# A change to a kernel

A Trainium2 kernel in Tile. Each change is traced through the code before it is run; then its result is given, and at the end why.

## The inputs

From the reference program:

~~~python
D_MODEL = 1024
BATCH = 1
SEQ = 256
DEPTH = 2
SSD_HEADS = 16
SSD_HEAD_DIM = 64
SSD_WIDTH = SSD_HEADS * SSD_HEAD_DIM
SSD_GROUPS = 4
SSD_STATE = 128
CONV_K = 4
SSD_CHUNK = 128
CONV_DIM = SSD_WIDTH + 2 * SSD_GROUPS * SSD_STATE
ATT_HEADS = 16
ATT_HEAD_DIM = 64
ATT_WIDTH = ATT_HEADS * ATT_HEAD_DIM
ATT_BRANCHES = ((128, 1), (512, 4), (2048, 16))
BAND_BLOCK = 128
MIX_WIDTH = SSD_WIDTH + ATT_WIDTH
IN_PROJ = SSD_WIDTH + CONV_DIM + SSD_HEADS + 3 * ATT_WIDTH
D_FF = 2816
EPS = 1e-6
kernel_name = "hymba_ssd_dilated_macaron"
_drawn_inputs = setup_inputs
def setup_inputs(seed: int = 0) -> dict:
    key = jax.random.key(seed)
    ks = jax.random.split(key, 24)
    f = jnp.float32
    def normal(k, shape, scale):
        return jax.random.normal(k, shape, f) * scale
    def gain(k, shape):
        return 1.0 + 0.02 * jax.random.normal(k, shape, f)
    dt = jnp.exp(jax.random.uniform(ks[10], (DEPTH, SSD_HEADS), f)
                 * (math.log(0.1) - math.log(0.001)) + math.log(0.001))
    return {
        "x": jax.random.normal(ks[0], (BATCH, SEQ, D_MODEL), f),
        "ffn1_norm": gain(ks[1], (DEPTH, D_MODEL)),
        "ffn1_w_gate": normal(ks[2], (DEPTH, D_MODEL, D_FF), D_MODEL ** -0.5),
        "ffn1_w_up": normal(ks[3], (DEPTH, D_MODEL, D_FF), D_MODEL ** -0.5),
        "ffn1_w_down": normal(ks[4], (DEPTH, D_FF, D_MODEL), D_FF ** -0.5),
        "mix_norm": gain(ks[5], (DEPTH, D_MODEL)),
        "w_in": normal(ks[6], (DEPTH, D_MODEL, IN_PROJ), D_MODEL ** -0.5),
        "conv_w": normal(ks[7], (DEPTH, CONV_K, CONV_DIM), CONV_K ** -0.5),
        "conv_b": normal(ks[8], (DEPTH, CONV_DIM), 0.02),
        "dt_bias": dt + jnp.log(-jnp.expm1(-dt)),
        "a_log": jnp.log(jax.random.uniform(ks[11], (DEPTH, SSD_HEADS), f, 1.0, 16.0)),
        "d_skip": gain(ks[12], (DEPTH, SSD_HEADS)),
        "ssd_norm": gain(ks[13], (DEPTH, SSD_WIDTH)),
        "q_norm": gain(ks[14], (DEPTH, ATT_HEAD_DIM)),
        "k_norm": gain(ks[15], (DEPTH, ATT_HEAD_DIM)),
        "w_out": normal(ks[16], (DEPTH, MIX_WIDTH, D_MODEL), MIX_WIDTH ** -0.5),
        "ffn2_norm": gain(ks[17], (DEPTH, D_MODEL)),
        "ffn2_w_gate": normal(ks[18], (DEPTH, D_MODEL, D_FF), D_MODEL ** -0.5),
        "ffn2_w_up": normal(ks[19], (DEPTH, D_MODEL, D_FF), D_MODEL ** -0.5),
        "ffn2_w_down": normal(ks[20], (DEPTH, D_FF, D_MODEL), D_FF ** -0.5),
    }
def setup_inputs(seed=0):
    import zlib
    import numpy as np
    out = dict(_drawn_inputs(seed))
    spreads = {}
    factors = {'ffn1_norm': 3.906,
     'd_skip': 32.189,
     'ssd_norm': 12.201,
     'q_norm': 29.007,
     'k_norm': 28.73,
     'ffn2_norm': 5.934,
     'conv_b': 3.195,
     'a_log': 2.781}
    for name, (base, spread) in spreads.items():
        noise = np.random.default_rng([zlib.crc32(name.encode()), seed]).standard_normal(out[name].shape)
        drawn = base * np.exp(spread * noise) if base else spread * noise
        out[name] = __import__('jax').numpy.asarray(drawn.astype(out[name].dtype))
    for name, factor in factors.items():
        out[name] = (out[name] * factor).astype(out[name].dtype)
    return out
~~~

## The kernel

This version passes the check below.

~~~python
from contextlib import ExitStack, nullcontext
import concourse.bass as bass
import concourse.tile as tile
from concourse import mybir
from concourse._compat import with_exitstack
F32 = mybir.dt.float32
F32R = mybir.dt.float32r
BF16 = mybir.dt.bfloat16
I32 = mybir.dt.int32
AF = mybir.ActivationFunctionType
OP = mybir.AluOpType
AX = mybir.AxisListType
PSUM = bass.MemoryType.PSUM
DEPTH = 2
D = 1024
KT = D // 128
FF = 2816
FT = FF // 128
NH = 16
E = 64
G = 4
W_BUFS = 4
HMAX = 1088
EPS = 1e-6
RSQRT_SEED = 0x5F3759DF
RSQRT_C = (1.8759771596373107, -1.2508363206084185, 0.37486048818084644)
TR_POS = 2
QKV_ORDER = ((0, 0), (0, 1), (0, 2), (1, 0), (1, 1), (1, 2))
FFN_SLOTS = "f" * 10 + "m" * 7 + "eeee" + "m"
RING = 5
HOLD = True
LAG = 2
PAIR_LAG = (1, 4, 2)
URGENT = 300
AHEAD = 100
TAIL = (6, 6, 6)
XBC_ORDER = (4, 5, 6, 7, 0, 1, 2, 3)
OUT_SLOTS = "m" * 8 + "o" * 8
PAIR_GAP = (5, 4)
@with_exitstack
def tile_hybrid_trunk(ctx: ExitStack, tc: tile.TileContext, x, w_ffn_in, w_ffn_down, w_z, w_dtz,
                      w_xbc, w_qkv, w_out, norms, conv_wb, head_par, qk_norm, consts, out):
    nc = tc.nc
    vec, act, pool, pe = nc.vector, nc.scalar, nc.gpsimd, nc.tensor
    cst = ctx.enter_context(tc.tile_pool(name="cst", bufs=1))
    wp = ctx.enter_context(tc.tile_pool(name="wp", bufs=W_BUFS))
    hp = ctx.enter_context(tc.tile_pool(name="hp", bufs=1))
    big = ctx.enter_context(tc.tile_pool(name="big", bufs=1))
    wk = ctx.enter_context(tc.tile_pool(name="wk", bufs=2))
    sm = ctx.enter_context(tc.tile_pool(name="sm", bufs=1))
    ps = ctx.enter_context(tc.tile_pool(name="ps", bufs=4, space=PSUM))
    pt = ctx.enter_context(tc.tile_pool(name="pt", bufs=2, space=PSUM))
    xs = [cst.tile([128, D], F32, name=f"x{t}") for t in range(2)]
    for b in range(2):
        nc.sync.dma_start(xs[0][:, b * 512:(b + 1) * 512], x[0, 0:128, b * 512:(b + 1) * 512])
    first_c = cst.tile([128, 128 + DEPTH * 2 * KT], F32, name="first_c")
    nc.scalar.dma_start(first_c, consts[:, 0:128 + DEPTH * 2 * KT])
    ident = first_c[:, 0:128]
    wcol = first_c[:, 128:].rearrange("p (l f k) -> p l f k", l=DEPTH, f=2)
    cc = cst.tile([128, 640], F32, name="cc")
    tri, low, amask = cc[:, 0:128], cc[:, 128:256], cc[:, 256:640]
    low_r = cst.tile([128, 128], F32R, name="low_r")
    hpar = cst.tile([128, DEPTH, 3, NH], F32, name="hpar")
    cw = cst.tile([128, DEPTH, 16, 5], F32, name="cw")
    qkw = cst.tile([128, DEPTH, 2], F32, name="qkw")
    def small_params():
        nc.sync.dma_start(cc, consts[:, 128 + DEPTH * 2 * KT:])
        nc.sync.dma_start(hpar, bass.AP(tensor=head_par.tensor, offset=head_par.offset,
                                        ap=[[0, 128], [3 * NH, DEPTH], [NH, 3], [1, NH]]))
        nc.sync.dma_start(cw, conv_wb)
        nc.sync.dma_start(qkw, qk_norm)
        pool.tensor_scalar(qkw[:, :, 0], qkw[:, :, 0], 0.125, None, op0=OP.mult)
        pool.tensor_copy(low_r, low)
    PIECES = []
    for layer in range(DEPTH):
        def ffn_pieces(f):
            for j in range(FF // 256):
                for a in range(2):
                    PIECES.append((w_ffn_in[layer, f, j, a], 2048, "ff"))
            for j in range(FT // 2):
                PIECES.append((w_ffn_down[layer, f, j], 2048, FFN_SLOTS[2 * j:2 * j + 2] if f == 0 else "ff"))
        ffn_pieces(0)
        PIECES.append((w_dtz[layer], 2176, "mm"))
        for j in (2, 0, 1):
            PIECES.append((w_z[layer, j], 2048, "mm"))
        for j in XBC_ORDER:
            PIECES.append((w_xbc[layer, j], 2048, "mm"))
        for b, i in QKV_ORDER:
            for k in range(2):
                PIECES.append((w_qkv[layer, i, b, k], 2048, "mm"))
        for j in range(8):
            PIECES.append((w_out[layer, j], 2048, OUT_SLOTS[2 * j:2 * j + 2]))
        ffn_pieces(1)
    guard = {}
    def behind(engine):
        return tc.issue_after(guard[engine].ins) if engine in guard else nullcontext()
    class Stream:
        def __init__(self):
            self.piece = 0
            self.sub = 0
            self.w = []
            self.ready = []
            self.dmas = 0
            self.free = {f"r{i}": -1 for i in range(RING)}
            self.free.update({f"e{i}": -1 for i in range(4)})
            self.now = 0
            self.hold = False
        def fetch(self):
            while self.dmas < min(2 * len(PIECES), 2 * self.piece + self.sub + W_BUFS):
                ap, n, _ = PIECES[self.dmas // 2]
                s, i = n // 2, self.dmas % 2
                w = wp.tile([128, HMAX], F32, tag="w", name="w")
                nc.sync.dma_start(w[:, :s], ap[:, i * s:(i + 1) * s])
                self.w.append(w)
                self.dmas += 1
                if self.dmas == 2:
                    nc.sync.dma_start(xs[1], x[0, 128:256, :])
        def pump(self, halves=2 * len(PIECES)):
            while 2 * self.piece + self.sub < halves and not self.hold:
                self.fetch()
                _, n, kind = PIECES[self.piece]
                s = n // 2
                kind = kind[self.sub]
                ok = [k for k, v in self.free.items() if v is not None and v < self.now
                      and not (k[0] == "e" and kind == "m") and not (k[0] == "r" and kind == "e")]
                if not ok:
                    return
                slot = min(ok, key=lambda k: (k[0] == "r") if kind == "o" else self.free[k])
                self.free[slot] = None
                if slot[0] == "r":
                    h = hp.tile([128, HMAX], F32R, tag=slot + "h", name="wh")[:, :s]
                    l = hp.tile([128, HMAX], F32R, tag=slot + "l", name="wl")[:, :s]
                else:
                    e = wk.tile([128, 2, 1024], F32R, tag=slot, name="we", bufs=1)
                    h, l = e[:, 0, :], e[:, 1, :]
                src = self.w[2 * self.piece + self.sub][:, :s]
                with behind("act"):
                    self.high = act.copy(h, src)
                with behind("vec"):
                    self.low = vec.tensor_tensor(l, src, h.bitcast(F32), op=OP.subtract)
                self.ready.append((h, l, slot))
                self.sub += 1
                if self.sub == 2:
                    self.sub = 0
                    self.piece += 1
        def take(self):
            if not self.ready:
                assert not self.hold
                self.pump()
            return self.ready.pop(0)
        def done(self, half):
            self.free[half[2]] = self.now
    st = Stream()
    threads = []
    events = set()
    def spawn(gen, delay=0):
        threads.append([delay, gen])
    def tick():
        st.now += 1
        st.pump()
        for th in list(threads):
            if th[0] > 0:
                th[0] -= 1
                continue
            try:
                th[0] = (next(th[1]) or 1) - 1
            except StopIteration:
                threads.remove(th)
    def until(*evs):
        while not all(e in events for e in evs):
            assert threads
            tick()
    def after(*evs):
        while not all(e in events for e in evs):
            yield 1
    def split(h_out, l_out, src):
        copy = act.copy(h_out, src)
        return copy, vec.tensor_tensor(l_out, src, h_out.bitcast(F32), op=OP.subtract)
    def rsqrt(v, shape, v2=None):
        m = sm.tile(shape, F32, tag="rs_m", name="rs_m", bufs=2)
        y = sm.tile(shape, F32, tag="rs_y", name="rs_y", bufs=2)
        a = sm.tile(shape, F32, tag="rs_a", name="rs_a", bufs=2)
        if v2 is None:
            vec.tensor_scalar(m, v, EPS, None, op0=OP.add)
        else:
            vec.scalar_tensor_tensor(m, v, EPS, v2, op0=OP.add, op1=OP.add)
        vec.tensor_scalar(a.bitcast(I32), m.bitcast(I32), 1, None, op0=OP.logical_shift_right)
        vec.tensor_scalar(y.bitcast(I32), a.bitcast(I32), -1, RSQRT_SEED, op0=OP.mult, op1=OP.add)
        vec.tensor_tensor(a, y, y, op=OP.mult)
        vec.tensor_tensor(a, a, m, op=OP.mult)
        b = sm.tile(shape, F32, tag="rs_b", name="rs_b", bufs=2)
        vec.tensor_scalar(b, a, RSQRT_C[2], RSQRT_C[1], op0=OP.mult, op1=OP.add)
        vec.tensor_tensor(b, b, a, op=OP.mult)
        vec.scalar_tensor_tensor(y, b, RSQRT_C[0], y, op0=OP.add, op1=OP.mult)
        vec.tensor_tensor(a, y, y, op=OP.mult)
        vec.scalar_tensor_tensor(a, a, -0.5, m, op0=OP.mult, op1=OP.mult)
        vec.scalar_tensor_tensor(y, a, 1.5, y, op0=OP.add, op1=OP.mult)
        return y
    def norm_weight(layer, which, queue=nc.gpsimd):
        t = wk.tile([128, D], F32, tag="nw", name="nw", bufs=1)
        row = norms[layer, which]
        queue.dma_start(t, bass.AP(tensor=row.tensor, offset=row.offset, ap=[[0, 128], [1, D]]))
        return t
    def tok(t):
        return slice(t * 128, (t + 1) * 128)
    def mm3(o, ah, al, bh, bl, first, last):
        pe.matmul(o, ah, bh, start=first, stop=False)
        pe.matmul(o, ah, bl, start=False, stop=False)
        guard["pe"] = pe.matmul(o, al, bh, start=False, stop=last)
    def urgent(f):
        def g(*a, **k):
            with tc.high_priority(offset=URGENT):
                return f(*a, **k)
        return g
    def transpose_norm(t, xn, xT):
        for b in range(2):
            p = pt.tile([128, 4, 128], F32, tag="tr", name="tr")
            for i in range(4):
                k = 4 * b + i
                pe.transpose(p[:, i, :], xn[:, k * 128:(k + 1) * 128], ident)
            guard["act"], guard["vec"] = urgent(split)(xT[0][:, 4 * b:4 * b + 4, tok(t)], xT[1][:, 4 * b:4 * b + 4, tok(t)], p)
    def transpose_raw(t, w, xT, between=None):
        for b in range(2):
            p = pt.tile([128, 4, 128], F32, tag="tr", name="tr")
            for i in range(4):
                k = 4 * b + i
                pe.transpose(p[:, i, :], xs[t][:, k * 128:(k + 1) * 128], ident)
            kb = slice(4 * b, 4 * b + 4)
            with tc.high_priority(offset=URGENT):
                if b:
                    guard["vec"] = vec.tensor_tensor(xT[0][:, kb, tok(t)], p,
                                                     w[:, kb, None].to_broadcast([128, 4, 128]), op=OP.mult)
                else:
                    for i in range(4):
                        guard["act"] = act.activation(xT[0][:, i, tok(t)], p[:, i, :], AF.Copy, scale=w[:, i:i + 1])
            hold = tc.issue_after(between().ins) if between and b else nullcontext()
            with tc.high_priority(offset=URGENT), hold:
                for i in range(4):
                    k = 4 * b + i
                    guard["vec"] = vec.scalar_tensor_tensor(xT[1][:, k, tok(t)], p[:, i, :], w[:, k:k + 1],
                                                            xT[0][:, k, tok(t)].bitcast(F32),
                                                            op0=OP.mult, op1=OP.subtract)
    @urgent
    def residual(t, acc, scale):
        for b in range(2):
            n = slice(b * 512, (b + 1) * 512)
            vec.scalar_tensor_tensor(xs[t][:, n], acc[t][b], scale, xs[t][:, n], op0=OP.mult, op1=OP.add)
    def squares(t, ss):
        xn = wk.tile([128, D], F32, tag="xn", name="xn")
        for b in range(2):
            n = slice(b * 512, (b + 1) * 512)
            act.activation(xn[:, n], xs[t][:, n], AF.Square, scale=1.0 / 32, accum_out=ss[:, b, t:t + 1])
    def xT_tiles():
        return (big.tile([128, KT, 256], F32R, tag="xTh", name="xTh"),
                big.tile([128, KT, 256], F32R, tag="xTl", name="xTl"))
    @urgent
    def normed(t, wB, acc=None, scale=None):
        xn = wk.tile([128, D], F32, tag="xn", name="xn")
        ss = sm.tile([128, 2], F32, tag="ss", name="ss", bufs=2)
        for b in range(2):
            n = slice(b * 512, (b + 1) * 512)
            if acc is not None:
                vec.scalar_tensor_tensor(xs[t][:, n], acc[t][b], scale, xs[t][:, n], op0=OP.mult, op1=OP.add)
            if wB is None:
                nc.sync.dma_start(out[0, t * 128:(t + 1) * 128, n], xs[t][:, n])
            else:
                sq = act.activation(xn[:, n], xs[t][:, n], AF.Square, scale=1.0 / 32, accum_out=ss[:, b:b + 1])
                if b:
                    guard["act"] = sq
        if wB is None:
            return None
        r = rsqrt(ss[:, 0:1], [128, 1], ss[:, 1:2])
        for b in range(2):
            n = slice(b * 512, (b + 1) * 512)
            guard["vec"] = vec.scalar_tensor_tensor(xn[:, n], xs[t][:, n], r, wB[:, n], op0=OP.mult, op1=OP.mult)
        return xn
    def mm_pair(name, n):
        return [ps.tile([128, 512], F32, tag="mm", name=f"{name}{i}")[:, :n] for i in range(2)]
    def unit_first(n, xT, t, halves, o, low_last=False):
        kper = KT // len(halves)
        last = []
        for a, hf in enumerate(halves):
            if low_last:
                for i, (p, q) in enumerate(((0, 0), (1, 0), (0, 1))):
                    for k in range(kper):
                        kk = kper * a + k
                        guard["pe"] = pe.matmul(o, xT[p][:, kk, tok(t)], hf[q][:, k * n:(k + 1) * n],
                                                start=kk == 0 and i == 0, stop=kk == KT - 1 and i == 2)
            for k in range(0 if low_last else kper):
                c = slice(k * n, (k + 1) * n)
                kk = kper * a + k
                mm3(o, xT[0][:, kk, tok(t)], xT[1][:, kk, tok(t)], hf[0][:, c], hf[1][:, c],
                    kk == 0, kk == 7)
            last.append(guard["pe"])
            if t:
                st.done(hf)
            tick()
        return last
    def unit_tok(n, kper, xT, o):
        for a in range(KT // kper):
            hf = st.take()
            for t in range(2):
                for k in range(kper):
                    c = slice(k * n, (k + 1) * n)
                    kk = kper * a + k
                    mm3(o[t], xT[0][:, kk, tok(t)], xT[1][:, kk, tok(t)], hf[0][:, c], hf[1][:, c],
                        kk == 0, kk == KT - 1)
                if t:
                    st.done(hf)
                tick()
    def unit_ch(xT, o):
        for a in range(2):
            hf = st.take()
            for i in range(2):
                for k in range(4):
                    c = slice(k * 256 + 128 * i, k * 256 + 128 * i + 128)
                    kk = 4 * a + k
                    mm3(o[i], hf[0][:, c], hf[1][:, c], xT[0][:, kk, :], xT[1][:, kk, :],
                        kk == 0, kk == KT - 1)
                if i:
                    st.done(hf)
                tick()
    def project_out(nk, yT, tail, scale, norm, need=None):
        wB = None
        acc = [mm_pair(f"acc{t}", 512) for t in range(2)]
        def step(k, t, b, hf):
            n = slice(b * 512, (b + 1) * 512)
            yh, yl = [a[:, 0, tok(t)] for a in yT(k)]
            mm3(acc[t][b], yh, yl, hf[0][:, n], hf[1][:, n], k == 0, k == nk - 1)
        for k in range(0, nk - tail, 2):
            hf = [st.take(), st.take()] if k + 1 < nk - tail else [st.take()]
            if need:
                until(need(k + len(hf) - 1))
            for t in range(2):
                for i, h in enumerate(hf):
                    for b in range(2):
                        step(k + i, t, b, h)
                    if t:
                        st.done(h)
                    tick()
            if wB is None and k >= nk // 2 and norm is not None and norm[1] == 1:
                wB = norm_weight(*norm)
        late = [(k, st.take()) for k in range(nk - tail, nk)]
        if need:
            until(need(nk - 1))
        st.hold = HOLD and norm is not None
        for b in range(2):
            for i, (k, h) in enumerate(late):
                step(k, 0, b, h)
                if i % 2:
                    tick()
        xT = xT_tiles() if norm is not None else None
        raw = norm is not None and norm[1] != 1
        if raw:
            w = wcol[:, norm[0], norm[1] // 2, :]
            ss = sm.tile([128, 2, 2], F32, tag="ss2", name="ss2")
            residual(0, acc, scale)
            squares(0, ss)
        else:
            xn = normed(0, wB, acc, scale)
        for b in range(2):
            for i, (k, h) in enumerate(late):
                if b and i == tail - TR_POS and xT:
                    if raw:
                        transpose_raw(0, w, xT)
                    else:
                        transpose_norm(0, xn, xT)
                step(k, 1, b, h)
                if b:
                    st.done(h)
                if i % 2:
                    tick()
        if raw:
            residual(1, acc, scale)
            squares(1, ss)
            xn = (urgent(rsqrt)(ss[:, 0, :], [128, 2], ss[:, 1, :]), w)
        else:
            xn = normed(1, wB, acc, scale)
        st.hold = False
        return xT, xn
    def ffn(layer, f, xT, xn, norm, tail):
        hA = [big.tile([128, 16, 256], F32R, tag=f"yA{i}", name=f"hA{i}") for i in range(2)]
        hB = [big.tile([128, FT - 16, 256], F32R, tag=f"yB{i}", name=f"hB{i}") for i in range(2)]
        def hT(k, n=1):
            return [a[:, k:k + n, :] for a in hA] if k < 16 else [b[:, k - 16:k - 16 + n, :] for b in hB]
        def rest(j, h):
            yield 4
            p = pt.tile([128, 2, 256], F32, tag="tr", name="tr")
            for i in range(2):
                for t in range(2):
                    pe.transpose(p[:, i, tok(t)], h[:, t, i * 128:(i + 1) * 128], ident)
            split(*hT(2 * j, 2), p)
        r, w = xn
        def gated(p, sg, h, t):
            act.activation(sg[:, t, :], p[:, 0:256], AF.Silu, scale=r[:, t:t + 1])
            vec.scalar_tensor_tensor(h[:, t, :], p[:, 256:512], r[:, t:t + 1], sg[:, t, :],
                                     op0=OP.mult, op1=OP.mult)
        for j in range(FF // 256):
            sg = wk.tile([128, 2, 256], F32, tag="t2", name="sg", bufs=5)
            h = wk.tile([128, 2, 256], F32, tag="t2", name="hh", bufs=5)
            p = mm_pair("pgu", 512)
            if j == 0:
                halves = [st.take() for _ in range(4)]
                begin = layer == 0 and f == 0
                for t in range(2):
                    if t:
                        with tc.issue_after(last[2].ins) if begin else nullcontext():
                            transpose_raw(1, w, xT)
                        if begin:
                            small_params()
                    last = unit_first(512, xT, t, halves, p[t], begin and not t)
                    gated(p[t], sg, h, t)
            else:
                unit_tok(512, 2, xT, p)
                for t in range(2):
                    gated(p[t], sg, h, t)
            spawn(rest(j, h))
        return project_out(FT, hT, tail, 0.5, norm)
    def mixer(layer, xT, xn, norm, tail):
        yTh, yTl = [big.tile([128, 16, 256], F32R, tag=f"yA{i}", name=f"yT{i}") for i in range(2)]
        xB = [big.tile([128, 6, 256], F32, tag=f"yB{i}", name=f"xB{i}") for i in range(2)]
        bias, dsk = hpar[:, layer, 0, :], hpar[:, layer, 2, :]
        wB = norm_weight(layer, 2)
        events.clear()
        zv = wk.tile([128, 2, D], F32, tag="e2", name="zv", bufs=1)
        zs = [zv[:, 0, :], zv[:, 1, :]]
        sh = [128, 2, NH]
        u = sm.tile(sh, F32, tag="u", name="u")
        dt = sm.tile(sh, F32, tag="dt", name="dt")
        adt = sm.tile(sh, F32, tag="adt", name="adt")
        adh = sm.tile(sh, F32R, tag="adh", name="adh")
        adl = sm.tile(sh, F32, tag="adl", name="adl")
        dec = sm.tile(sh, F32, tag="dec", name="dec")
        ea = sm.tile([128, NH], F32, tag="ea", name="ea")
        dtd = sm.tile([128, NH], F32, tag="dtd", name="dtd")
        def step_sizes():
            yield from after(*[f"xbc{j}" for j in range(8)])
            e = sm.tile(sh, F32, tag="sp_e", name="sp_e")
            vec.scalar_tensor_tensor(e, u, -1.0, u, op0=OP.mult, op1=OP.min)
            first = act.activation(e, e, AF.Exp)
            with tc.issue_after(first.ins):
                act.activation(ea, hpar[:, layer, 1, :], AF.Exp)
            yield 1
            s = sm.tile(sh, F32, tag="sp_s", name="sp_s")
            vec.tensor_scalar(s, e, 2.0, None, op0=OP.add)
            vec.reciprocal(s, s)
            vec.tensor_tensor(s, s, e, op=OP.mult)
            s2 = sm.tile(sh, F32, tag="sp_s2", name="sp_s2")
            vec.tensor_tensor(s2, s, s, op=OP.mult)
            a = sm.tile(sh, F32, tag="sp_a", name="sp_a")
            vec.tensor_scalar(a, s2, 1.0 / 15, None, op0=OP.mult)
            for n in (13, 11, 9, 7, 5, 3):
                vec.scalar_tensor_tensor(a, a, 1.0 / n, s2, op0=OP.add, op1=OP.mult)
            vec.scalar_tensor_tensor(a, a, 1.0, s, op0=OP.add, op1=OP.mult)
            vec.tensor_scalar(dt, u, 0.0, None, op0=OP.max)
            vec.scalar_tensor_tensor(dt, a, 2.0, dt, op0=OP.mult, op1=OP.add)
            vec.scalar_tensor_tensor(adt, dt, -1.0, ea[:, None, :].to_broadcast(sh),
                                     op0=OP.mult, op1=OP.mult)
            vec.tensor_copy(adh, adt)
            vec.tensor_tensor(adl, adt, adh.bitcast(F32), op=OP.subtract)
            yield 1
            pd = pt.tile(sh, F32, tag="s", name="pd")
            pe.matmul(pd[:, 0, :], low, adt[:, 0, :], start=True, stop=True)
            pe.matmul(pd[:, 1, :], tri, adt[:, 1, :], start=True, stop=True)
            act.activation(dec, pd, AF.Exp)
            vec.tensor_tensor(dtd, dec[:, 0, :], dt[:, 0, :], op=OP.mult)
            events.add("dt")
        a2, z1 = [st.take(), st.take()], [st.take(), st.take()]
        for t in range(2):
            if t:
                transpose_norm(1, xn, xT)
            p2, p1 = mm_pair("pz", 272)
            unit_first(272, xT, t, a2, p2)
            vec.tensor_tensor(u[:, t, :], p2[:, 256:272], bias, op=OP.add)
            act.activation(zs[t][:, 768:1024], p2[:, 0:256], AF.Silu)
            unit_first(256, xT, t, z1, p1[:, :256])
            act.activation(zs[t][:, 512:768], p1[:, :256], AF.Silu)
        spawn(step_sizes())
        pz = mm_pair("pz", 512)
        unit_tok(512, 2, xT, pz)
        for t in range(2):
            act.activation(zs[t][:, 0:512], pz[t], AF.Silu)
        bT, cT = [b[:, 0:4, :] for b in xB]
        btok = xB[0][:, 4:6, :].rearrange("p a (b n) -> p (a b) n", n=128)
        xdt = wk.tile([128, 2, 2, 512], F32, tag="e3", name="xdt", bufs=1)
        def conv(j, p, dst, ev):
            cv = wk.tile([128, 2, 256], F32, tag="t2", name="cv", bufs=5)
            for i in range(2):
                c = cw[:, layer, 2 * j + i, :]
                act.activation(cv[:, i, :], p[i], AF.Identity, scale=c[:, 3:4], bias=c[:, 4:5])
                for d in (1, 2, 3):
                    vec.scalar_tensor_tensor(cv[:, i, d:], p[i][:, :256 - d], c[:, 3 - d:4 - d],
                                             cv[:, i, d:], op0=OP.mult, op1=OP.add)
            yield 2
            act.activation(dst, cv, AF.Silu)
            events.add(ev)
        def b_tokens():
            yield from after("xbc4", "xbc5")
            yield LAG
            p = pt.tile([128, 4, 128], F32, tag="tr", name="tr")
            for g in range(G):
                pe.transpose(p[:, g, :], bT[:, g, 0:128], ident)
            act.copy(btok, p)
            events.add("btok")
        ssq = sm.tile([128, 2, G], F32, tag="ssq", name="ssq")
        xg_t, xd_t = {}, {}
        def group_in(g, cx):
            hs = slice(4 * g, 4 * g + 4)
            yield from after(f"xbc{g}", "btok")
            if g >= 2:
                yield from after(f"y{g - 2}1")
            yield LAG
            p = pt.tile([128, 2, 2, 128], F32, tag="tr", name="tr")
            for t in range(2):
                for i in range(2):
                    pe.transpose(p[:, t, i, :], cx[:, i, tok(t)], ident)
            xg = xdt[:, g % 2, 0, :].rearrange("p (t h e) -> p t h e", t=2, e=E)
            xd = xdt[:, g % 2, 1, :].rearrange("p (t h e) -> p t h e", t=2, e=E)
            xg_t[g], xd_t[g] = xg, xd
            act.copy(xg, p.rearrange("p t i (h e) -> p t (i h) e", e=E))
            yield from after("dt")
            xe = wk.tile([128, 4, E], F32, tag="xe", name="xe", bufs=1)
            vec.tensor_tensor(xe, xg[:, 0], dtd[:, hs, None].to_broadcast([128, 4, E]), op=OP.mult)
            for t in range(2):
                vec.tensor_tensor(xd[:, t], xg[:, t], dt[:, t, hs, None].to_broadcast([128, 4, E]), op=OP.mult)
            for t in range(2):
                vec.tensor_tensor(xg[:, t], xg[:, t], dsk[:, hs, None].to_broadcast([128, 4, E]), op=OP.mult)
            yield 2
            pst = pt.tile([128, 256], F32, tag="s", name="pst")
            pe.matmul(pst, btok[:, g, :], xe.rearrange("p h e -> p (h e)"), start=True, stop=True)
            s_g = xB[1][:, 4 + g % 2, :]
            act.copy(s_g, pst)
            events.add(f"xg{g}")
            for t in range(2):
                yield from group_out(g, t, s_g)
        m_t = {}
        def decay_mask(g, t):
            hs = slice(4 * g, 4 * g + 4)
            yield from after("dt")
            rh = wk.tile([128, 4, 128], F32R, tag="t2", name="rh", bufs=5)
            rl = wk.tile([128, 4, 128], F32R, tag="t2", name="rl", bufs=5)
            for i in range(4):
                h = 4 * g + i
                act.activation(rh[:, i, :], tri, AF.Copy, scale=adh.bitcast(F32)[:, t, h:h + 1])
                act.activation(rl[:, i, :], tri, AF.Copy, scale=adl[:, t, h:h + 1])
            yield 3
            pseg = pt.tile([128, 4, 128], F32, tag="s", name="pseg")
            pe.matmul(pseg, low_r, rh, start=True, stop=False)
            pe.matmul(pseg, low_r, rl, start=False, stop=True)
            m = wk.tile([128, 4, 128], F32, tag="m", name="m", bufs=2)
            act.activation(m, pseg, AF.Exp)
            yield from after("xbc4", "xbc5", "xbc6", "xbc7")
            pcb = pt.tile([128, 128], F32, tag="s", name="pcb")
            pe.matmul(pcb, bT[:, g, tok(t)], cT[:, g, tok(t)], start=True, stop=True)
            cb = wk.tile([128, 128], F32, tag="cb", name="cb")
            vec.tensor_tensor(cb, pcb, tri, op=OP.mult)
            vec.tensor_tensor(m, m, cb[:, None, :].to_broadcast([128, 4, 128]), op=OP.mult)
            m_t[g, t] = m
            events.add(f"m{g}{t}")
        def group_out(g, t, s_g):
            hs = slice(4 * g, 4 * g + 4)
            gs = slice(256 * g, 256 * g + 256)
            yield from after(f"m{g}{t}")
            yield 1
            m, xg, xd = m_t[g, t], xg_t[g], xd_t[g]
            py = pt.tile([128, 4, E], F32, tag="s", name="py")
            for i in range(4):
                pe.matmul(py[:, i, :], m[:, i, :], xd[:, t, i, :], start=True, stop=True)
            y = wk.tile([128, 4, E], F32, tag="yo", name="y", bufs=3)
            vec.tensor_tensor(y, py, xg[:, t], op=OP.add)
            if t:
                po = pt.tile([128, 4, E], F32, tag="s", name="po")
                pe.matmul(po.rearrange("p h e -> p (h e)"), cT[:, g, tok(1)], s_g, start=True, stop=True)
                tmp = wk.tile([128, 4, E], F32, tag="yo", name="yo", bufs=3)
                vec.tensor_tensor(tmp, po, dec[:, 1, hs, None].to_broadcast([128, 4, E]), op=OP.mult)
                vec.tensor_tensor(y, y, tmp, op=OP.add)
            vec.tensor_tensor(zs[t][:, gs], y.rearrange("p h e -> p (h e)"), zs[t][:, gs], op=OP.mult)
            yield 2
            junk = wk.tile([128, 256], F32, tag="yo", name="junk", bufs=3)
            act.activation(junk, zs[t][:, gs], AF.Square, scale=1.0 / 16, accum_out=ssq[:, t, g:g + 1])
            events.add(f"y{g}{t}")
        def groups_norm():
            yield from after(*[f"y{g}{t}" for g in range(G) for t in range(2)])
            r = rsqrt(ssq, [128, 2, G])
            for g in range(G):
                gs = slice(256 * g, 256 * g + 256)
                for t in range(2):
                    vec.scalar_tensor_tensor(zs[t][:, gs], zs[t][:, gs], r[:, t, g:g + 1], wB[:, gs],
                                             op0=OP.mult, op1=OP.mult)
                yield 1
                p = pt.tile([128, 2, 2, 128], F32, tag="tr", name="tr")
                for t in range(2):
                    for i in range(2):
                        pe.transpose(p[:, i, t, :], zs[t][:, 256 * g + 128 * i:256 * g + 128 * i + 128], ident)
                split(yTh[:, 2 * g:2 * g + 2, :], yTl[:, 2 * g:2 * g + 2, :],
                      p.rearrange("p i t n -> p i (t n)"))
                events.add(f"o{2 * g}")
                events.add(f"o{2 * g + 1}")
        def masks():
            for g in range(G):
                for t in range(2):
                    yield from decay_mask(g, t)
                    if 2 * g + t >= 1:
                        gg, tt = divmod(2 * g + t - 1, 2)
                        yield from after(f"y{gg}{tt}")
        spawn(b_tokens())
        spawn(masks())
        cxs = []
        for j in XBC_ORDER:
            p = mm_pair("pc", 256)
            unit_ch(xT, p)
            if j >= 4:
                dst = (bT if j < 6 else cT)[:, 2 * (j % 2):2 * (j % 2) + 2, :]
                spawn(conv(j, p, dst, f"xbc{j}"))
            else:
                cx = wk.tile([128, 2, 256], F32, tag="cx", name="cx", bufs=2)
                spawn(conv(j, p, cx, f"xbc{j}"))
                spawn(group_in(j, cx))
        spawn(groups_norm())
        qT = wk.tile([128, 8, 256], F32, tag="e0", name="qT", bufs=1)
        kz = wk.tile([128, 4, 2, 256], F32, tag="e1", name="kz", bufs=1)
        pool.memset(kz[64:128, :, 0, :], 0.0)
        pool.memset(kz[0:64, :, 1, :], 0.0)
        vt = [wk.tile([128, D], F32, tag="xn", name=f"vt{t}") for t in range(2)]
        def qk_norm_T(which, b, pp):
            ss = sm.tile([128, 2, 8], F32, tag="qss", name="qss")
            for t in range(2):
                sq = wk.tile([128, 8, E], F32, tag="t2", name="sq", bufs=5)
                act.activation(sq.rearrange("p h e -> p (h e)"), pp[t], AF.Square, scale=1.0 / 8)
                vec.tensor_reduce(ss[:, t, :], sq, axis=AX.X, op=OP.add)
            rr = rsqrt(ss, [128, 2, 8])
            qn = []
            for t in range(2):
                q = wk.tile([128, 8, E], F32, tag="t2", name="qn", bufs=5)
                vec.tensor_tensor(q, pp[t].rearrange("p (h e) -> p h e", e=E),
                                  rr[:, t, :, None].to_broadcast([128, 8, E]), op=OP.mult)
                qn.append(q.rearrange("p h e -> p (h e)"))
            yield 3
            for t in range(2):
                p = pt.tile([128, 4, 128], F32, tag="tr", name="tr")
                for i in range(4):
                    pe.transpose(p[:, i, :], qn[t][:, i * 128:(i + 1) * 128], ident)
                w = qkw[:, layer, which:which + 1]
                if which:
                    for i in range(2):
                        o = slice(64 * i, 64 * i + 64)
                        act.activation(kz[o, :, i, tok(t)], p[o], AF.Copy, scale=w[o])
                else:
                    act.activation(qT[:, 4 * b:4 * b + 4, tok(t)], p, AF.Copy, scale=w)
            events.add(f"qk{which}{b}")
        class Ahead:
            def __init__(self, eng):
                self.eng = eng
            def __getattr__(self, op):
                def call(*a, **k):
                    with tc.high_priority(offset=AHEAD):
                        return getattr(self.eng, op)(*a, **k)
                return call
        avec, aact = Ahead(vec), Ahead(act)
        RNG = (slice(0, 256), slice(256, 384))
        def head_pair(pr):
            b = pr // 4
            yield from after(f"qk0{b}", f"qk1{b}")
            if pr >= 2:
                yield from after(f"o{6 + pr}")
            yield 1
            scs = []
            for i in range(2):
                p = pt.tile([128, 384], F32, tag="s", name="psc")
                pe.matmul(p[:, 0:256], qT[:, pr, 128:256], kz[:, pr % 4, i, :], start=True, stop=True)
                pe.matmul(p[:, 256:384], qT[:, pr, 0:128], kz[:, pr % 4, i, 0:128], start=True, stop=True)
                sc = wk.tile([128, 384], F32, tag="sc", name="sc", bufs=4)
                nm = sm.tile([128, 2], F32, tag="nm", name="nm", bufs=4)
                den = sm.tile([128, 2], F32, tag="den", name="den", bufs=4)
                for j, c in enumerate(RNG):
                    avec.tensor_tensor_reduce(sc[:, c], p[:, c], amask[:, c], scale=-1.0, scalar=3e38,
                                             op0=OP.add, op1=OP.min, accum_out=nm[:, j:j + 1])
                for j, c in enumerate(RNG):
                    aact.activation(sc[:, c], sc[:, c], AF.Exp, bias=nm[:, j:j + 1], scale=-1.0,
                                   accum_out=den[:, j:j + 1])
                avec.reciprocal(den, den)
                for j, c in enumerate(RNG):
                    avec.tensor_scalar(sc[:, c], sc[:, c], den[:, j:j + 1], None, op0=OP.mult)
                scs.append(sc)
                yield PAIR_LAG[i]
            yield from after(f"v{b}")
            pTs = []
            for i in range(2):
                ptr = pt.tile([128, 3, 128], F32, tag="tr", name="tr")
                pe.transpose(ptr[:, 0, :], scs[i][:, 256:384], ident)
                pe.transpose(ptr[:, 1, :], scs[i][:, 0:128], ident)
                pe.transpose(ptr[:, 2, :], scs[i][:, 128:256], ident)
                pT = wk.tile([128, 384], F32, tag="cx", name="pT", bufs=2)
                aact.copy(pT, ptr.rearrange("p a n -> p (a n)"))
                pTs.append(pT)
            yield PAIR_LAG[2]
            po = pt.tile([128, 256], F32, tag="s", name="po")
            for i in range(2):
                h, o = 2 * pr + i, slice(64 * i, 64 * i + 64)
                pe.matmul(po[o, :], vt[0][:, h * E:(h + 1) * E], pTs[i][:, 0:256], start=True, stop=False)
                pe.matmul(po[o, 128:256], vt[1][:, h * E:(h + 1) * E], pTs[i][:, 256:384], start=False, stop=True)
            with tc.high_priority(offset=AHEAD):
                split(yTh[:, 8 + pr, :], yTl[:, 8 + pr, :], po)
            events.add(f"o{8 + pr}")
        def attention(b):
            yield from after(f"qk0{b}", f"qk1{b}")
            for i in range(4):
                spawn(head_pair(4 * b + i))
                yield PAIR_GAP[b]
        for b in range(2):
            spawn(attention(b))
        for b, which in QKV_ORDER:
            pp = mm_pair("pq", 512)
            unit_tok(512, 2, xT, pp)
            if which < 2:
                spawn(qk_norm_T(which, b, pp))
            else:
                for t in range(2):
                    act.copy(vt[t][:, 512 * b:512 * b + 512], pp[t])
                events.add(f"v{b}")
        return project_out(16, lambda k: [a[:, k:k + 1, :] for a in (yTh, yTl)], tail, 1.0, norm,
                           need=lambda k: f"o{k}")
    idle = wk.tile([128, 512], BF16, tag="yo", name="idle", bufs=3)
    vec.memset(idle, 0.0)
    idle_out = pt.tile([128, 512], F32, tag="s", name="idle_out")
    def keep_warm(n):
        for _ in range(n):
            pe.matmul(idle_out, idle[:, 0:128], idle, start=True, stop=True)
    act.activation(idle[:, 0:1], idle[:, 0:1], AF.Silu)
    keep_warm(6)
    xT = xT_tiles()
    st.fetch()
    w = wcol[:, 0, 0, :]
    def first_cast():
        st.pump(2)
        return st.low
    transpose_raw(0, w, xT, first_cast)
    keep_warm(7)
    ss = sm.tile([128, 2, 2], F32, tag="ss2", name="ss2")
    with tc.issue_after(st.high.ins):
        squares(0, ss)
    st.pump(4)
    with tc.issue_after(st.high.ins):
        squares(1, ss)
    xn = (urgent(rsqrt)(ss[:, 0, :], [128, 2], ss[:, 1, :]), w)
    for layer in range(DEPTH):
        xT, xn = ffn(layer, 0, xT, xn, (layer, 1), TAIL[0])
        xT, xn = mixer(layer, xT, xn, (layer, 3), TAIL[1])
        xT, xn = ffn(layer, 1, xT, xn, (layer + 1, 0) if layer + 1 < DEPTH else None, TAIL[2])
_OUTS = [((1, 256, 1024), "float32")]
def _pack(w, kper, n):
    import numpy as np
    lead = w.shape[:-2]
    K, N = w.shape[-2:]
    w = w.reshape(lead + (K // (128 * kper), kper, 128, N // n, n))
    o = len(lead)
    w = w.transpose(tuple(range(o)) + (o, o + 3, o + 2, o + 1, o + 4))
    return np.ascontiguousarray(w).reshape(lead + (K // (128 * kper), N // n, 128, kper * n))
def _layout(inp):
    import numpy as np
    a = {k: np.asarray(v) for k, v in inp.items()}
    r = {"x": a["x"]}
    ffn_in = []
    for f in (1, 2):
        gu = [a[f"ffn{f}_w_{n}"].reshape(DEPTH, D, FF // 256, 256) for n in ("gate", "up")]
        ffn_in.append(_pack(np.stack(gu, axis=3).reshape(DEPTH, D, 2 * FF), 4, 512).transpose(0, 2, 1, 3, 4))
    r["w_ffn_in"] = np.stack(ffn_in, axis=1)
    r["w_ffn_down"] = np.stack([_pack(a[f"ffn{f}_w_down"], 2, 1024)[:, :, 0] for f in (1, 2)], axis=1)
    w = a["w_in"]
    z0 = _pack(w[:, :, 0:512], 4, 512)[:, :, 0]
    z1 = _pack(w[:, :, 512:768], 8, 256)[:, :, 0]
    r["w_z"] = np.concatenate([z0, z1], axis=1)
    zd = np.concatenate([w[:, :, 768:1024], w[:, :, 3072:3088]], axis=2)
    r["w_dtz"] = _pack(zd, 8, 272)[:, 0, 0]
    r["w_xbc"] = _pack(w[:, :, 1024:3072], 8, 256)[:, 0]
    r["w_qkv"] = np.stack([_pack(w[:, :, 3088 + 1024 * i:4112 + 1024 * i], 4, 512).transpose(0, 2, 1, 3, 4)
                           for i in range(3)], axis=1)
    r["w_out"] = _pack(a["w_out"], 2, 1024)[:, :, 0]
    r["norms"] = np.stack([a["ffn1_norm"], a["mix_norm"], a["ssd_norm"], a["ffn2_norm"]], axis=1)
    cw = np.concatenate([a["conv_w"], a["conv_b"][:, None, :]], axis=1)
    r["conv_wb"] = cw.reshape(DEPTH, 5, 16, 128).transpose(3, 0, 2, 1)
    r["head_par"] = np.stack([a["dt_bias"], a["a_log"], a["d_skip"]], axis=1)
    qk = np.stack([a["q_norm"], a["k_norm"]], axis=1)
    r["qk_norm"] = np.concatenate([qk, qk], axis=2).transpose(2, 0, 1)
    i = np.arange(128)
    ident = np.eye(128)
    tri = i[:, None] <= i[None, :]
    low = i[:, None] > i[None, :]
    t = np.arange(256)
    dist = t[:, None] - t[None, :]
    count = sum(((dist >= 0) & (dist % d == 0) & (dist // d <= w // d)).astype(int)
                for w, d in ((128, 1), (512, 4), (2048, 16)))
    mask = np.where(count > 0, np.log(np.maximum(count, 1)), -1e30)
    ncol = np.stack([a["ffn1_norm"], a["ffn2_norm"]], axis=1).reshape(DEPTH * 2 * KT, 128).T
    r["consts"] = np.concatenate([ident, ncol, tri, low, mask[128:], mask[:128, :128]], axis=1).astype(np.float32)
    return {k: np.ascontiguousarray(v) for k, v in r.items()}
_ORDER = ["x", "w_ffn_in", "w_ffn_down", "w_z", "w_dtz", "w_xbc", "w_qkv", "w_out", "norms",
          "conv_wb", "head_par", "qk_norm", "consts"]
def kernel(**inputs):
    import numpy as _np
    import concourse.bacc as _bacc
    import concourse.tile as _tile
    from concourse import mybir as _mybir
    from concourse.bass_utils import run_bass_kernel_spmd as _run
    packed = _layout(inputs)
    nc = _bacc.Bacc("TRN2", target_bir_lowering=False, num_devices=1)
    arrays, args = {}, []
    for name in _ORDER:
        a = packed[name]
        arrays[f"in_{name}_dram"] = a
        args.append(nc.dram_tensor(f"in_{name}_dram", a.shape, _mybir.dt.from_np(a.dtype), kind="ExternalInput").ap())
    for i, (shape, dtype) in enumerate(_OUTS):
        dt = _mybir.dt.from_np(_np.dtype(dtype))
        args.append(nc.dram_tensor(f"out_{i}_dram", shape, dt, kind="ExternalOutput").ap())
    with _tile.TileContext(nc) as tc:
        tile_hybrid_trunk(tc, *args)
    r = _run(nc, [arrays], core_ids=[0])
    return r.results[0]["out_0_dram"]
~~~

## The check

Each version is built for the chip and then run in the instruction-level simulator with its race detector on. The run must end, and the outputs must be finite and agree with the reference within bounds. A version can fail by a data race, a semaphore race, a deadlock, NaN or inf, wrong values, a read of memory that it has not written, or a refusal by the build. The simulator fills memory that was never written with NaN and refuses most reads of bytes that still belong to an earlier tile. Tile gives a tile its slot at its first write; tiles of one tag take their slots in the order in which the code first writes them, while other ready work may be reordered; a deadlock over slots is found when the kernel is built.

## Change 1, to the kernel above

~~~diff
--- before.py
+++ after.py
@@ -49,6 +49,7 @@
     wk = ctx.enter_context(tc.tile_pool(name="wk", bufs=2))
     sm = ctx.enter_context(tc.tile_pool(name="sm", bufs=1))
     ps = ctx.enter_context(tc.tile_pool(name="ps", bufs=4, space=PSUM))
+    dr = ctx.enter_context(tc.tile_pool(name="dr", bufs=2, space=bass.MemoryType.DRAM))
     pt = ctx.enter_context(tc.tile_pool(name="pt", bufs=2, space=PSUM))
     xs = [cst.tile([128, D], F32, name=f"x{t}") for t in range(2)]
     for b in range(2):
@@ -59,7 +60,6 @@
     wcol = first_c[:, 128:].rearrange("p (l f k) -> p l f k", l=DEPTH, f=2)
     cc = cst.tile([128, 640], F32, name="cc")
     tri, low, amask = cc[:, 0:128], cc[:, 128:256], cc[:, 256:640]
-    low_r = cst.tile([128, 128], F32R, name="low_r")
     hpar = cst.tile([128, DEPTH, 3, NH], F32, name="hpar")
     cw = cst.tile([128, DEPTH, 16, 5], F32, name="cw")
     qkw = cst.tile([128, DEPTH, 2], F32, name="qkw")
@@ -70,7 +70,6 @@
         nc.sync.dma_start(cw, conv_wb)
         nc.sync.dma_start(qkw, qk_norm)
         pool.tensor_scalar(qkw[:, :, 0], qkw[:, :, 0], 0.125, None, op0=OP.mult)
-        pool.tensor_copy(low_r, low)
     PIECES = []
     for layer in range(DEPTH):
         def ffn_pieces(f):
@@ -428,11 +427,11 @@
         u = sm.tile(sh, F32, tag="u", name="u")
         dt = sm.tile(sh, F32, tag="dt", name="dt")
         adt = sm.tile(sh, F32, tag="adt", name="adt")
-        adh = sm.tile(sh, F32R, tag="adh", name="adh")
-        adl = sm.tile(sh, F32, tag="adl", name="adl")
+        nac = sm.tile(sh, F32, tag="nac", name="nac")
         dec = sm.tile(sh, F32, tag="dec", name="dec")
         ea = sm.tile([128, NH], F32, tag="ea", name="ea")
         dtd = sm.tile([128, NH], F32, tag="dtd", name="dtd")
+        acum = dr.tile([2 * NH, 128], F32, tag="acum", name="acum")
         def step_sizes():
             yield from after(*[f"xbc{j}" for j in range(8)])
             e = sm.tile(sh, F32, tag="sp_e", name="sp_e")
@@ -456,13 +455,18 @@
             vec.scalar_tensor_tensor(dt, a, 2.0, dt, op0=OP.mult, op1=OP.add)
             vec.scalar_tensor_tensor(adt, dt, -1.0, ea[:, None, :].to_broadcast(sh),
                                      op0=OP.mult, op1=OP.mult)
-            vec.tensor_copy(adh, adt)
-            vec.tensor_tensor(adl, adt, adh.bitcast(F32), op=OP.subtract)
             yield 1
-            pd = pt.tile(sh, F32, tag="s", name="pd")
+            pd = pt.tile([128, 3, NH], F32, tag="s", name="pd")
             pe.matmul(pd[:, 0, :], low, adt[:, 0, :], start=True, stop=True)
-            pe.matmul(pd[:, 1, :], tri, adt[:, 1, :], start=True, stop=True)
-            act.activation(dec, pd, AF.Exp)
+            pe.matmul(pd[:, 1:3, :], tri, adt, start=True, stop=True)
+            act.activation(nac, pd[:, 1:3, :], AF.Copy, scale=-1.0)
+            act.activation(dec[:, 0, :], pd[:, 0, :], AF.Exp)
+            act.activation(dec[:, 1, :], pd[:, 2, :], AF.Exp)
+            ptr = pt.tile([2 * NH, 128], F32, tag="tr", name="ptr")
+            pe.transpose(ptr, nac.rearrange("p t h -> p (t h)"), ident)
+            rows = sm.tile([2 * NH, 128], F32, tag="rows", name="rows")
+            act.activation(rows, ptr, AF.Copy, scale=-1.0)
+            nc.gpsimd.dma_start(acum, rows)
             vec.tensor_tensor(dtd, dec[:, 0, :], dt[:, 0, :], op=OP.mult)
             events.add("dt")
         a2, z1 = [st.take(), st.take()], [st.take(), st.take()]
@@ -534,27 +538,21 @@
             for t in range(2):
                 yield from group_out(g, t, s_g)
         m_t = {}
-        def decay_mask(g, t):
-            hs = slice(4 * g, 4 * g + 4)
-            yield from after("dt")
-            rh = wk.tile([128, 4, 128], F32R, tag="t2", name="rh", bufs=5)
-            rl = wk.tile([128, 4, 128], F32R, tag="t2", name="rl", bufs=5)
+        def sums(g, t):
+            r0 = NH * t + 4 * g
+            ac = wk.tile([128, 4, 128], F32, tag="t2", name="ac", bufs=5)
+            nc.gpsimd.dma_start(ac, acum[r0:r0 + 4, :][None].to_broadcast([128, 4, 128]))
+            return ac
+        def decay_mask(g, t, ac):
+            m = wk.tile([128, 4, 128], F32, tag="m", name="m", bufs=2)
             for i in range(4):
-                h = 4 * g + i
-                act.activation(rh[:, i, :], tri, AF.Copy, scale=adh.bitcast(F32)[:, t, h:h + 1])
-                act.activation(rl[:, i, :], tri, AF.Copy, scale=adl[:, t, h:h + 1])
-            yield 3
-            pseg = pt.tile([128, 4, 128], F32, tag="s", name="pseg")
-            pe.matmul(pseg, low_r, rh, start=True, stop=False)
-            pe.matmul(pseg, low_r, rl, start=False, stop=True)
-            m = wk.tile([128, 4, 128], F32, tag="m", name="m", bufs=2)
-            act.activation(m, pseg, AF.Exp)
+                act.activation(m[:, i, :], ac[:, i, :], AF.Exp, bias=nac[:, t, 4 * g + i:4 * g + i + 1])
             yield from after("xbc4", "xbc5", "xbc6", "xbc7")
             pcb = pt.tile([128, 128], F32, tag="s", name="pcb")
             pe.matmul(pcb, bT[:, g, tok(t)], cT[:, g, tok(t)], start=True, stop=True)
             cb = wk.tile([128, 128], F32, tag="cb", name="cb")
             vec.tensor_tensor(cb, pcb, tri, op=OP.mult)
-            vec.tensor_tensor(m, m, cb[:, None, :].to_broadcast([128, 4, 128]), op=OP.mult)
+            vec.scalar_tensor_tensor(m, m, 1.0, cb[:, None, :].to_broadcast([128, 4, 128]), op0=OP.min, op1=OP.mult)
             m_t[g, t] = m
             events.add(f"m{g}{t}")
         def group_out(g, t, s_g):
@@ -597,9 +595,14 @@
                 events.add(f"o{2 * g}")
                 events.add(f"o{2 * g + 1}")
         def masks():
+            yield from after("dt")
+            ac = sums(0, 0)
+            yield 3
             for g in range(G):
                 for t in range(2):
-                    yield from decay_mask(g, t)
+                    now, n = ac, 2 * g + t + 1
+                    ac = sums(n // 2, n % 2) if n < 2 * G else None
+                    yield from decay_mask(g, t, now)
                     if 2 * g + t >= 1:
                         gg, tt = divmod(2 * g + t - 1, 2)
                         yield from after(f"y{gg}{tt}")
~~~

### Trace

1. The hunks, in order.
- New DRAM pool `dr`, bufs=2.
- `low_r` and its `pool.tensor_copy` are removed.
- `adh`, `adl` give way to `nac` [128,2,16]; new DRAM tile `acum` [32,128].
- `step_sizes`: `pd` grows to [128,3,16] (tag "s"); `nac`, `dec` come from three activations; new `ptr` [32,128] (tag "tr"), `rows` in `sm`, and a GpSimd DMA `rows` to `acum`.
- `sums` broadcasts four rows of `acum` into `ac` (tag "t2", bufs=5); `decay_mask` drops `rh`, `rl`, `pseg` and takes `Exp` of `ac` with bias `nac`; the last multiply gains `min` with 1.0.
- `masks` waits for "dt" and prefetches `ac` one trip ahead.

2. Removed names. `low_r`, `adh`, `adl`, `rh`, `rl`, `pseg` and the local `hs` were read only in removed lines. The removed `after("dt")` reappears at the head of `masks`, before `sums(0, 0)`, and `events.add("dt")` follows `nc.gpsimd.dma_start(acum, rows)`. So every read of `acum` and `nac` is traced after its write.

3. `pd`. `tri[k,m]` is 1 for k ≤ m, and a matmul gives lhsT.T @ rhs, so `pe.matmul(pd[:, 1:3, :], tri, adt, ...)` writes the inclusive cumulative sum A[m,t,h] to columns 16..47. The tile is 48 × 4 = 192 bytes, inside one bank. Does the second `start=True` destroy columns 0..15? The Trainium skill, PSUM — Partial Sum Buffer, states that a first matmul clears the written-bits of the bank and keeps the data. Both groups are single matmuls, so nothing accumulates later and columns 0..15 stay valid. `dec[:, 0, :]` reads `pd[:, 0, :]`, and `dec[:, 1, :]` reads `pd[:, 2, :]`, the sum for t=1. Both equal the old values.

4. Transpose and round trip. `nac` = −A. The input viewed as [128,32] transposes to `ptr` [32,128], fp32, in PSUM. `rows` = −`ptr` = +A, with row index 16t+h, written on all 32 partitions by ScalarE. The DMA source is SBUF, not PSUM, and there is no cast. In `sums`, r0 = 16t+4g: (0,0) reads rows 0..3, (0,1) rows 16..19, (2,0) rows 8..11, (3,1) rows 28..31. All lie within 32 rows, and they match `nac[:, t, 4g+i]`.

5. Are the write and the reads of `acum` ordered? The Trainium skill, DMA: Bandwidth & Descriptors, warns that two DMAs on one queue are not ordered and need the completion semaphore; it also allows a repeated source. `acum` is a pool tile (`dr.tile`), so Tile tracks the read-after-write and places that wait. Each layer makes one `acum`.

6. Slots of "t2". Prefetch order: ac(0,0), then ac(0,1) before `decay_mask(0,0)`; on trip n=7 ac(3,1) is fetched, and at n=8 `ac` is None. Each `ac` is released by its four Exps, which need an "m" slot. On trip (1,0), `m` is the third tile of two slots; it is traced after `after("y00")`, which closes trip (0,1), so the readers of m(0,0) are already traced. At most two `ac` are open, as `rh` and `rl` were, but the prefetched one stays open across `after(f"y{gg}{tt}")`. Meanwhile `qk_norm_T` opens up to two `qn` across `yield 3`, which are freed by transposes that do not depend on masks. One `ac` plus two `qn` plus `sq` is four of five. No cycle is seen, though the full tick interleaving is not traced. `ptr` in "tr" is read at once by the `rows` activation and adds no long hold.

7. Intended values. m[p,i,f] = exp(A[f] − A[p]). The old `pseg[p,f]` summed adt[k] over p < k ≤ f, which equals A[f] − A[p] for f ≥ p. For f < p the old sum was empty: exponent 0, value 1, then zeroed by `tri` in `cb`. The new exponent for f < p is A[f] − A[p] = sum of |adt[k]| over f < k ≤ p, since adt = −dt·ea is negative. That is a positive number, and `act.activation(m[:, i, :], ac[:, i, :], AF.Exp, bias=...)` has no clamp before the Exp.

8. How large is it? `a_log` is log U(1,16) times 2.781, so `ea` = U^2.781. With ln 16 = 2.773, the top is exp(7.71) ≈ 2230; for U = 8.5, exp(5.95) ≈ 385. `dt` = softplus(u), where u is a projection with spread about 1 plus a bias between about −6.9 and −2.25. A middle `dt` is about 0.01, and the projection raises the mean by about exp(0.5) = 1.65. A middle head has |adt| ≈ 385 × 0.0165 ≈ 6 per token, and over 127 tokens about 800. fp32 exp overflows above 88.7. The limit needs a mean |adt| under 0.7; even dt = 0.001 with `ea` = 1000 gives 1.65. Among the 16 heads of layer 0, most exceed it. The Exp therefore writes +inf, or a saturated value, into the lower triangle of `m`.

9. Does a later line close it? `vec.scalar_tensor_tensor(m, m, 1.0, cb..., op0=OP.min, op1=OP.mult)` computes min(m,1)·cb. min(+inf,1) = 1, and `cb` is pcb × 0 = 0 for f < p, so the product is 0, not NaN. The Trainium skill, ScalarE: Activation LUTs, describes clamping of out-of-range inputs and gives +inf for an infinite input; it does not say what a finite input of 800 returns. The exponent itself is finite. So the inf lives in `m` between the Exp and the `min`, and the matmul in `group_out` sees only finite values. The `min` clamps only after the inf has been written to an SBUF tile and read by VectorE as an operand. An inf on the way counts as a failure; whether this transient one stops the run is not decided by a printed line.

10. Accuracy if the run continues. The exponent is now a difference of two large sums. In the worst head, |adt| near 2230 × 0.16 ≈ 350 gives |A| up to about 45,000, where the fp32 spacing is 2^-8 ≈ 0.004. On the diagonal `ac` and the bias hold the same value with opposite sign, provided the transpose is exact, so m = 1. Off-diagonal terms in such heads are about exp(−350) = 0. In middle heads |A| ≈ 800 has spacing 6e-5 on terms near exp(−6). `y` also carries the skip term with `d_skip` ≈ 32. The error is small.

11. Space. `rows` adds 512 bytes per partition and `nac` 128; `low_r` (512), `adh` and `adl` (128 each) go. `ac` has the size of `rh`, 2 KiB. PSUM tags are unchanged.

12. Weighing. No race, slot cycle, illegal operand or index fault came out of steps 2 to 6 and 11. The overflow of step 8 does not depend on the schedule: it occurs in the first `decay_mask` calls of layer 0, where fp32 exp of exponents in the hundreds gives inf in `m`. It is the first fault met. The case for a pass is step 9: `op0=OP.min` removes the inf before any output. A slot deadlock or wrong values rank well below both. The forecast is failure by inf on the way, with a substantial chance of a pass.

Verdict before the run: it produces NaN or inf (chance of passing: 40 in 100).

### Result

The version produced NaN or inf.

~~~text
NonfiniteError: dt.float32@ac_2550_set:[[512, 128], [1, 128]]_acted has 6108 nonfinite elements, 37.2802734375%
~~~

## Trying a fix

Steps 7 to 9 found it: the message's 6108 nonfinite of 128 × 128 elements (37.28%) on `ac_2550` are likely the unclamped `Exp` of one head, below the diagonal. A repair can bound the exponent at 0 before the `Exp`; the `min` with 1.0 comes too late.

~~~diff
--- before.py
+++ after.py
@@ -547,5 +547,7 @@
             m = wk.tile([128, 4, 128], F32, tag="m", name="m", bufs=2)
             for i in range(4):
-                act.activation(m[:, i, :], ac[:, i, :], AF.Exp, bias=nac[:, t, 4 * g + i:4 * g + i + 1])
+                vec.tensor_scalar(ac[:, i, :], ac[:, i, :], nac[:, t, 4 * g + i:4 * g + i + 1], 0.0,
+                                  op0=OP.add, op1=OP.min)
+            act.activation(m, ac, AF.Exp)
             yield from after("xbc4", "xbc5", "xbc6", "xbc7")
             pcb = pt.tile([128, 128], F32, tag="s", name="pcb")
~~~

Each exponent is now min(A[f] − A[p], 0), so `Exp` gives at most about 1, and the lower triangle is still zeroed by `cb`. No tile is added; `ac` is rewritten in place and released by one `Exp`, so the slot order is kept. The risks left are rounding in the difference of large sums, and a fault later in the run, such as in the `acum` round trip, that the stop hid. Chance of passing: 87 in 100.

The patched version passed the check.

The run confirms that bounding the exponent at 0 before the `Exp` ends the stop, and the simulator's outputs agree with the reference; the patched version was not run on a chip. The patch cures the fault. It gives up the fused bias: four VectorE operations now rewrite `ac` ahead of one `Exp`. The `min` with 1.0 in `decay_mask` is left and now has almost nothing to clamp. The bound did not have to be 0: by the code, any bound of 0 or more that keeps the exponent below the overflow at 88.7 leaves the result of `Exp` finite, and the `min` and the zeros of `cb` do the rest.

## Why change 1 failed

The message names `ac` with the suffix `_acted`, and in change 1 only the `Exp` reads `ac`: the nonfinite result is refused at the activation that produces it, so a later `op0=OP.min` cannot help. Before the change, the sum through `low_r` was empty for f < p, so the exponent was 0 there and never positive. By the code, min(+inf, 1) times a zero of `cb` is 0, so likely only the checker objects.

The trace in hindsight. Steps 7 and 8 decided it and hold. The doubt of step 9, whether an inf that lives only between the Exp and the `min` stops the run, is settled: it does, at the activation itself. Step 6 rested on a tick interleaving that it did not trace; the patched version keeps the same `sums` prefetch in "t2" and passes, which settles the slot doubt. It also keeps the difference of two cumulative sums, so the error that step 10 called small stays within the check's bounds in the simulator.

To carry over. When a masked segment sum is replaced by a difference of cumulative sums, check the sign and size of the exponent in the masked-out triangle with the real input scales. To pass this check, a clamp or a mask has to act on the exponent before the Exp, since a `min` on the result leaves an inf on the way.
